# A change to a kernel

A Trainium2 kernel in raw Bass. Each change is traced through the code before it is run; then its result is given, and at the end why.

## The inputs

From the reference program:

~~~python
D_MODEL = 1024
BATCH = 1
SEQ = 2048
DEPTH = 2
CHUNK = 64
HEAD_DIM = 64
RMS_EPS = 1e-6
ATTN_SCALE = HEAD_DIM ** -0.5
A_HEADS = 4
A_V_DIM = 2 * HEAD_DIM
A_QK = A_HEADS * 2 * HEAD_DIM
A_WIDTH = A_HEADS * A_V_DIM
A_Q_BLOCK = 128
B_HEADS = 8
B_KV_HEADS = 2
B_GROUP = B_HEADS // B_KV_HEADS
B_WIDTH = B_HEADS * HEAD_DIM
B_KV = B_KV_HEADS * HEAD_DIM
WINDOW = 128
WINDOW_CHUNKS = WINDOW // CHUNK
T5_BUCKETS = 32
T5_MAX_DIST = 128
C_HEADS = 16
C_WIDTH = C_HEADS * HEAD_DIM
C_LEFT_CHUNKS = 8
C_BAND = (C_LEFT_CHUNKS + 1) * CHUNK
C_REL_CLIP = 128
EVEN_SIZES = (A_QK, A_QK, A_WIDTH, A_WIDTH, B_WIDTH, B_KV, B_KV, B_WIDTH)
EVEN_IN = 2 * A_QK + 2 * A_WIDTH + 2 * B_WIDTH + 2 * B_KV
EVEN_OUT = A_WIDTH + B_WIDTH
ODD_IN = 4 * C_WIDTH
N_EVEN = (DEPTH + 1) // 2
N_ODD = DEPTH // 2
kernel_name = 'chunk_causal_hybrid_diffattn_swa_chunkattn'
_drawn_inputs = setup_inputs
def setup_inputs(seed: int = 0) -> dict:
    key = jax.random.key(seed)
    ks = jax.random.split(key, 12)
    def nrm(k, shape, scale):
        return jax.random.normal(k, shape, jnp.float32) * scale
    return {
        'x': nrm(ks[0], (BATCH, SEQ, D_MODEL), 1.0),
        'norm_g': 1.0 + nrm(ks[1], (DEPTH, D_MODEL), 0.02),
        'final_g': 1.0 + nrm(ks[2], (D_MODEL,), 0.02),
        't5_table': nrm(ks[3], (T5_BUCKETS, A_HEADS + B_HEADS), 0.2),
        'w_in_even': nrm(ks[4], (N_EVEN, D_MODEL, EVEN_IN), D_MODEL ** -0.5),
        'w_out_even': nrm(ks[5], (N_EVEN, EVEN_OUT, D_MODEL), EVEN_OUT ** -0.5),
        'lam_params': nrm(ks[6], (N_EVEN, 4, HEAD_DIM), 0.1),
        'subln_g': 1.0 + nrm(ks[7], (N_EVEN, A_V_DIM), 0.02),
        'sinks': nrm(ks[8], (N_EVEN, B_HEADS), 0.5),
        'w_in_odd': nrm(ks[9], (N_ODD, D_MODEL, ODD_IN), D_MODEL ** -0.5),
        'w_out_odd': nrm(ks[10], (N_ODD, C_WIDTH, D_MODEL), C_WIDTH ** -0.5),
        'c_rel_bias': nrm(ks[11], (N_ODD, C_HEADS, 2 * C_REL_CLIP + 1), 0.2),
    }
def setup_inputs(seed=0):
    import zlib
    import numpy as np
    out = dict(_drawn_inputs(seed))
    spreads = {}
    factors = {'norm_g': 4.019, 'final_g': 7.758, 'subln_g': 8.0, 'sinks': 64.0, 'c_rel_bias': 7.612}
    for name, (base, spread) in spreads.items():
        noise = np.random.default_rng([zlib.crc32(name.encode()), seed]).standard_normal(out[name].shape)
        drawn = base * np.exp(spread * noise) if base else spread * noise
        out[name] = jnp.asarray(drawn.astype(out[name].dtype))
    for name, factor in factors.items():
        out[name] = (out[name] * factor).astype(out[name].dtype)
    return out
~~~

## The kernel

This version passes the check below. Parts that the changes do not touch are left out, as marked.

~~~python
from contextlib import ExitStack
import concourse.bass as bass
from concourse import mybir
F32 = mybir.dt.float32
F32R = mybir.dt.float32r
ALU = mybir.AluOpType
ACT = mybir.ActivationFunctionType
AX = mybir.AxisListType
P = 128
SEQ, D = 2048, 1024
KC = D // P
TILES = SEQ // P
BLK = 512
NBLK = SEQ // BLK
TPB = BLK // P
HD = 64
EPS = 1e-6
SCALE = HD ** -0.5
A_HEADS, B_HEADS, B_GROUP, C_HEADS = 4, 8, 4, 16
# ... lines 20 to 24 left out
NEAR = 2 * P
REL = 383
SLAB = 256
WMAX = 320
# ... lines 29 to 51 left out
class Stage:
    def __init__(self, nc, ctx, name, before=None):
        self.nc, self.ctx, self.name, self.before = nc, ctx, name, before
        self.semaphores = []
    def clear_before(self, eng):
        for sem in self.before.semaphores if self.before else []:
            eng.sem_clear(sem)
    def sb(self, name, shape, dt=F32):
        return self.ctx.enter_context(self.nc.sbuf_tensor(f"{self.name}_{name}", shape, dt))
    def ps(self, name, shape):
        return self.ctx.enter_context(self.nc.psum_tensor(f"{self.name}_{name}", shape, F32))
    def sem(self, name):
        self.semaphores.append(self.ctx.enter_context(self.nc.semaphore(f"{self.name}_{name}")))
        return self.semaphores[-1]
    def sems(self, name, n):
        return [self.sem(f"{name}{i}") for i in range(n)]
def prepare(nc, before, keep, src, scr):
    with ExitStack() as ctx:
        st = Stage(nc, ctx, "prep", before)
# ... lines 71 to 77 left out
        row_a = st.sb("row_a", [A_HEADS, REL])
# ... lines 79 to 81 left out
        loaded, stored = st.sem("loaded"), st.sem("stored")
# ... lines 83 to 85 left out
        def _(sp):
# ... lines 87 to 91 left out
            sp.dma_start(lam_sb[:, :, :], src["lam_params"].partition_broadcast(P)[:, 0]).then_inc(loaded, 16)
            sp.dma_start(keep["sink"][:, :], src["sinks"].partition_broadcast(P)[:, 0]).then_inc(loaded, 16)
            sp.wait_ge(rows_set, 3)
            sp.dma_start(scr["row_a"], row_a[:, :]).then_inc(stored, 16)
            sp.dma_start(scr["row_b"], row_b[:, :]).then_inc(stored, 16)
            sp.dma_start(scr["row_c"], row_c[:, :]).then_inc(stored, 16)
            sp.wait_ge(stored, 48)
        @block.gpsimd
        def _(pool):
            st.clear_before(pool)
            nc.gpsimd.memset(keep["ident"][:, :], 0.0).then_inc(ident_set, 1)
# ... lines 103 to 105 left out
            nc.gpsimd.memset(keep["flip"][:, :], 0.0).then_inc(ident_set, 1)
# ... lines 107 to 114 left out
        def _(dve):
# ... lines 116 to 120 left out
            dve.wait_ge(loaded, 96)
# ... lines 122 to 130 left out
            nc.vector.tensor_scalar(row_a[:, :], row_a[:, :], tab_a[:, far:far + 1], -1.0, ALU.subtract, ALU.mult).then_inc(rows_set, 1)
            nc.vector.tensor_scalar(row_b[:, :], row_b[:, :], -1.0, None, ALU.mult).then_inc(rows_set, 1)
            nc.vector.tensor_scalar(row_c[:, :], row_c[:, :], tab_c[:, 0:1], -1.0, ALU.subtract, ALU.mult).then_inc(rows_set, 1)
            link(nc.vector.tensor_scalar(keep["sink"][:, :], keep["sink"][:, :], -1.0, None, ALU.mult))
            nc.vector.tensor_scalar(keep["sub_g"][:, :], sub_g[:, :], 1.0 - LAM_INIT, None, ALU.mult)
            dve.wait_ge(exps_set, 1)
            link(nc.vector.tensor_tensor(keep["nlam"][:, :], edots[:, 1:2], edots[:, 0:1], ALU.subtract))
            link(nc.vector.tensor_scalar(keep["nlam"][:, :], keep["nlam"][:, :], -LAM_INIT, None, ALU.add))
        return st
def project(nc, before, name, keep, x_dram, g_dram, w_dram, qk, gates, v_cols, qh, ql, gt, v_dram):
    with ExitStack() as ctx:
        st = Stage(nc, ctx, name, before)
        h_hi = st.sb("h_hi", [P, KC, SEQ], F32R)
        h_lo = st.sb("h_lo", [P, KC, SEQ], F32R)
        w_raw = st.sb("w_raw", [P, KC * WMAX])
        w_hi = st.sb("w_hi", [P, 2, KC * WMAX], F32R)
        w_lo = st.sb("w_lo", [P, 2, KC * WMAX], F32R)
        hi_out = st.sb("hi_out", [P, 2, BLK], F32R)
        lo_out = st.sb("lo_out", [P, 2, BLK], F32R)
# ... lines 150 to 152 left out
        g_sb = st.sb("g", [P, D])
        ssq, mean, root, inv = (st.sb(x, [P, TILES]) for x in ("ssq", "mean", "root", "inv"))
        turned = [st.ps(f"turned{i}", [P, KC, P]) for i in range(2)]
        acc = [st.ps(f"acc{i}", [P, BLK]) for i in range(4)]
        g_loaded = st.sem("g_loaded")
        x_buf = [x_sb[:, 0, :], x_sb[:, 1, :], f_out[:, :, :].rearrange("p a b -> p (a b)")]
        x_loaded = st.sems("x_loaded", 3)
        norm = g_dram is not None
        sq_done, mean_done, root_done, inv_done, xn_done, turned_done, h_hi_done, h_lo_done = (
            st.sem(x) for x in ("sq_done", "mean_done", "root_done", "inv_done", "xn_done", "turned_done", "h_hi_done", "h_lo_done"))
        w_loaded, w_hi_done, w_lo_done = (st.sem(x) for x in ("w_loaded", "w_hi_done", "w_lo_done"))
        mm_done, act_done, dve_done = (st.sem(x) for x in ("mm_done", "act_done", "dve_done"))
        stored_a, stored_b = st.sems("stored_a", 2), st.sems("stored_b", 2)
        held_pool = st.sem("held_pool")
        w_v = w_dram.rearrange("(c p) n -> p c n", p=P)
        x_v = x_dram.rearrange("(t p) d -> t p d", p=P)
        groups = []
        for factor, turns, col, col_step, row, row_step, n in qk:
            groups.append((turns, [(("qk", factor), [(col + j * SLAB, col_step, min(SLAB, n * P - j * SLAB))],
# ... lines 172 to 202 left out
        def act_unit(act, slab, v, du_, k, turn):
            kind, parts, _ = slab
            buf = v % 2
            act.wait_ge(mm_done, v + 1 + du_ * turn)
            if v >= 2:
                act.wait_ge(dve_done, v - 1 + du_ * turn)
                act.wait_ge(stored_a[buf], 16 * (v // 2) + 8 * du_ * turn)
            ps = acc[v % 4]
            if kind[0] == "qk":
                nc.scalar.activation(hi_out[:, buf, :], ps[:, :], ACT.Copy, scale=kind[1]).then_inc(act_done, 1)
            elif kind == "gate":
                nc.scalar.activation(sig[:, buf, :], ps[:, :], ACT.Sigmoid).then_inc(act_done, 1)
            else:
                n = sum(p[2] for p in parts) // 2
                nc.scalar.activation(f_out[:, buf, 0:n], ps[:, 0:n], ACT.Copy).then_inc(act_done, 1)
        def dve_unit(dve, slab, v, du_, k, turn):
            kind, parts, _ = slab
            buf = v % 2
            dve.wait_ge(act_done, v + 1 + du_ * turn)
            if v >= 2:
                dve.wait_ge(stored_a[buf], 16 * (v // 2) + 8 * du_ * turn)
                dve.wait_ge(stored_b[buf], 16 * (v // 2) + 8 * du_ * turn)
            ps = acc[v % 4]
            if kind[0] == "qk":
                nc.vector.scalar_tensor_tensor(out=lo_out[:, buf, :], in0=ps[:, :], scalar=kind[1], in1=hi_out[:, buf, :].bitcast(F32),
                                               op0=ALU.mult, op1=ALU.subtract).then_inc(dve_done, 1)
            elif kind == "gate":
                nc.vector.tensor_tensor(f_out[:, buf, :], ps[:, :], sig[:, buf, :], ALU.mult).then_inc(dve_done, 1)
            else:
                n = sum(p[2] for p in parts) // 2
                nc.vector.tensor_copy(f_out[:, buf, n:2 * n], ps[:, n:2 * n]).then_inc(dve_done, 1)
        @block.gpsimd
        def _(pool):
            st.clear_before(pool)
            def body(slab, s, ds_, u, du_, turn, before):
# ... lines 238 to 240 left out
                at = 0
                for first, step, width in slab[1]:
                    pool.dma_start(w_raw[:, 0:KC * n].rearrange("p (c n) -> p c n", c=KC)[:, :, at:at + width],
                                   w_v[:, :, bass.ds(first + step * turn, width)]).then_inc(w_loaded, 16 * (2 // len(slab[1])))
# ... lines 245 to 247 left out
                if s >= 2:
                    pool.wait_ge(mm_done, u - before + du_ * turn)
                pool.wait_ge(w_loaded, 32 * (s + 1) + 32 * ds_ * turn)
                stand(pool, held_pool)
                nc.gpsimd.tensor_copy(w_hi[:, s % 2, 0:KC * n], w_raw[:, 0:KC * n]).then_inc(w_hi_done, 1)
                pool.wait_ge(w_hi_done, s + 1 + ds_ * turn)
                nc.gpsimd.tensor_tensor(w_lo[:, s % 2, 0:KC * n], w_raw[:, 0:KC * n], w_hi[:, s % 2, 0:KC * n].bitcast(F32),
                                        ALU.subtract).then_inc(w_lo_done, 1)
            each_slab(pool, body)
        @block.sync
        def _(sp):
            if norm:
                sp.dma_start(g_sb[:, :], g_dram.partition_broadcast(P)).then_inc(g_loaded, 16)
            def store(slab, v, du_, k, turn):
                kind, parts, (row, row_step) = slab
                buf = v % 2
                if kind[0] == "qk":
                    chunks = parts[0][2] // P
                    b, c = divmod(k, chunks)
                    rows = bass.ds(row + c * P + row_step * turn, P)
                    sp.wait_ge(act_done, v + 1 + du_ * turn)
                    sp.dma_start(qh[rows, b * BLK:(b + 1) * BLK], hi_out[:, buf, :].bitcast(F32)).then_inc(stored_a[buf], 16)
                    sp.wait_ge(dve_done, v + 1 + du_ * turn)
                    sp.dma_start(ql[rows, b * BLK:(b + 1) * BLK], lo_out[:, buf, :].bitcast(F32)).then_inc(stored_b[buf], 16)
                elif kind == "gate":
                    b, c = divmod(k, 2)
                    rows = bass.ds(row + c * P + row_step * turn, P)
                    sp.wait_ge(dve_done, v + 1 + du_ * turn)
                    for part, sem in enumerate((stored_a[buf], stored_b[buf])):
                        at = part * BLK // 2
                        sp.dma_start(gt[rows, b * BLK + at:b * BLK + at + BLK // 2], f_out[:, buf, at:at + BLK // 2]).then_inc(sem, 16)
                else:
                    n = sum(p[2] for p in parts) // 2
                    sp.wait_ge(dve_done, v + 1 + du_ * turn)
                    for part, sem in enumerate((stored_a[buf], stored_b[buf])):
                        sp.dma_start(v_dram[k * P:(k + 1) * P, bass.ds(row + part * n + row_step * turn, n)],
                                     f_out[:, buf, part * n:(part + 1) * n]).then_inc(sem, 16)
            for t in range(TILES):
# ... lines 286 to 295 stand in the diff
                    for k in range(units_of(slab)):
                        store(slab, u + k, du_, k, turn)
            each_slab(sp, body)
            for sem in stored_a + stored_b:
                sp.wait_ge(sem, 16 * (total_units // 2))
        @block.scalar
        def _(act):
            first = groups[0][1][0]
# ... lines 304 to 310 left out
            act.wait_ge(w_loaded, 32)
            nc.scalar.activation(w_hi[:, 0, 0:n], w_raw[:, 0:n], ACT.Copy).then_inc(w_hi_done, 1)
            for t in range(TILES + 1):
                if norm and t < TILES:
                    act.wait_ge(mean_done, t + 1)
                    nc.scalar.activation(root[:, t:t + 1], mean[:, t:t + 1], ACT.Sqrt).then_inc(root_done, 1)
                    if t + 1 < TILES:
                        square(t + 1)
# ... lines 319 to 327 stand in the diff
                        act_unit(act, slab, u + k, du_, k, turn)
            each_slab(act, body)
        @block.vector
        def _(dve):
            first = groups[0][1][0]
# ... lines 333 to 344 left out
            for t in range(TILES + 1):
                if norm and t < TILES:
# ... lines 347 to 349 left out
                    nc.vector.scalar_tensor_tensor(out=x_buf[t % 3], in0=x_buf[t % 3], scalar=inv[:, t:t + 1],
                                                   in1=g_sb[:, :], op0=ALU.mult, op1=ALU.mult).then_inc(xn_done, 1)
                    if t + 1 < TILES:
                        mean_square(t + 1)
                if t == 0:
                    dve.wait_ge(w_hi_done, 1)
                    nc.vector.tensor_tensor(w_lo[:, 0, 0:n], w_raw[:, 0:n], w_hi[:, 0, 0:n].bitcast(F32), ALU.subtract).then_inc(w_lo_done, 1)
                if t >= 1:
# ... lines 358 to 366 stand in the diff
                        dve_unit(dve, slab, u + k, du_, k, turn)
            each_slab(dve, body)
        @block.tensor
        def _(pe):
            def transposes(t):
                if norm:
                    pe.wait_ge(xn_done, t + 1)
                else:
                    pe.wait_ge(x_loaded[t % 3], 16 * (t // 3 + 1))
                if t >= 2:
                    pe.wait_ge(h_lo_done, t - 1)
                for c in range(KC):
                    last = nc.tensor.transpose(turned[t % 2][:, c, :], x_buf[t % 3][:, c * P:(c + 1) * P], keep["ident"][:, :])
                last.then_inc(turned_done, 1)
            def body(slab, s, ds_, u, du_, turn, before):
                kind, parts, _ = slab
                n = sum(p[2] for p in parts)
# ... lines 384 to 392 stand in the diff
                    if v >= 4:
# ... lines 394 to 399 stand in the diff
                            if kind == "v":
                                last = nc.tensor.matmul(acc[v % 4][:, 0:n], ht[:, c, k * P:(k + 1) * P], wt[:, half, c * n:(c + 1) * n], **flags)
                            else:
                                b, cc = divmod(k, n // P)
                                last = nc.tensor.matmul(acc[v % 4][:, :], wt[:, half, c * n + cc * P:c * n + (cc + 1) * P],
                                                        ht[:, c, b * BLK:(b + 1) * BLK], **flags)
# ... lines 406 to 414 stand in the diff
        k_sb = [[st.sb(f"k{b}{m}", [P, SEQ], F32R) for m in range(2)] for b in range(2)]
        q_sb = [[[st.sb(f"q{b}{m}{s}", [P, SEQ], F32R) for s in range(2)] for m in range(2)] for b in range(2)]
        v_sb = st.sb("v", [P, 2, TILES, P])
        bias = st.sb("bias", [P, A_HEADS, BLK])
        prob = [[st.sb(f"prob{b}{m}", [P, SEQ]) for m in range(2)] for b in range(2)]
        prob_t = st.sb("prob_t", [P, 2, SEQ])
        bias_raw = prob[1][1][:, 0:A_HEADS * NEAR].rearrange("p (h j) -> p h j", h=A_HEADS)
# ... lines 422 to 434 left out
        head_loaded = [st.sems(f"head_loaded{b}_", NBLK) for b in range(2)]
        bias_loaded, flipped, bias_made, mask_set, chain = (st.sem(x) for x in ("bias_loaded", "flipped", "bias_made", "mask_set", "chain"))
        qk_done, max_done, exp_done, diff_done, turned_done, prob_t_done, pv_done, out_done, sq_done = (
            st.sem(x) for x in ("qk_done", "max_done", "exp_done", "diff_done", "turned_done", "prob_t_done", "pv_done", "out_done", "sq_done"))
        mean_done, root_done, norm_done, norm_turned, norm_out, stored = (
            st.sem(x) for x in ("mean_done", "root_done", "norm_done", "norm_turned", "norm_out", "stored"))
# ... lines 441 to 443 left out
        part = 0
        for g, (h, i) in enumerate(steps):
            for m in range(2):
# ... lines 447 to 449 left out
                for end in cuts:
                    parts[g, m].append((part, at, end - at))
                    at = end
                    part += 1
        turns = {}
        group = 0
        for g, (h, i) in enumerate(steps):
            turns[g] = []
            for at in range(0, i + 1, TPB):
                turns[g].append((group, at, min(TPB, i + 1 - at)))
                group += 1
        G = len(steps)
# ... lines 462 to 469 stand in the diff
                    sp.wait_ge(pv_done, TILES * (h - 1))
                for n in range(NBLK):
                    cols = slice(n * BLK, (n + 1) * BLK)
                    loaded = head_loaded[b][n]
                    for m in range(2):
                        q_at = (2 * h + m) * HD
                        k_at = A_W + q_at
                        for part_, at, other in ((scr["qh"], 0, HD), (scr["ql"], HD, 0)):
                            sp.dma_start(k_sb[b][m][at:at + HD, cols].bitcast(F32), part_[k_at:k_at + HD, cols]).then_inc(loaded, 16)
                            sp.dma_start(q_sb[b][m][0][at:at + HD, cols].bitcast(F32), part_[q_at:q_at + HD, cols]).then_inc(loaded, 16)
                            sp.dma_start(q_sb[b][m][1][other:other + HD, cols].bitcast(F32), part_[q_at:q_at + HD, cols]).then_inc(loaded, 16)
                    sp.dma_start(v_sb[:, b, n * TPB:(n + 1) * TPB, :],
                                 scr["v0"][cols, h * P:(h + 1) * P].rearrange("(t p) c -> p t c", p=P)).then_inc(loaded, 16)
            for h in range(A_HEADS):
                sp.wait_ge(norm_out, NBLK * (h + 1))
                sp.dma_start(scr["ot"][h * P:(h + 1) * P, :], prob[h // 2][h % 2][:, :]).then_inc(stored, 16)
            sp.wait_ge(stored, 16 * A_HEADS)
        @block.gpsimd
        def _(pool):
            st.clear_before(pool)
            nc.gpsimd.memset(bias[:, :, 0:BLK - NEAR], 0.0).then_inc(mask_set, 1)
            pool.wait_ge(mask_set, 1)
            pool.wait_ge(bias_made, A_HEADS // 2)
            nc.gpsimd.memset(bias[0:HD, :, BLK - HD:BLK], MASKED).then_inc(mask_set, 1)
        @block.tensor
        def _(pe):
            def qk(g, m, k):
# ... lines 497 to 499 left out
                if m == 0 and k == 0 and i % TPB == 0:
                    pe.wait_ge(head_loaded[h % 2][i // TPB], 16 * LOADS * (h // 2 + 1))
                n, at, tiles = parts[g, m][k]
# ... lines 503 to 509 left out
            def transposes(g, k):
                if k >= len(turns[g]):
                    return
                n, at, tiles = turns[g][k]
                pe.wait_ge(diff_done, n + 1)
                if n >= 2:
                    pe.wait_ge(prob_t_done, n - 1)
                for t in range(tiles):
                    last = nc.tensor.transpose(turned[n % 2][:, t * P:(t + 1) * P], prob[g % 2][0][:, (at + t) * P:(at + t + 1) * P], keep["ident"][:, :])
                last.then_inc(turned_done, 1)
            def pv(g, k):
# ... lines 521 to 523 left out
                n, at, tiles = turns[g][k]
                pe.wait_ge(prob_t_done, n + 1)
                if k == 0 and g >= 1:
                    pe.wait_ge(out_done, g)
                for t in range(at, at + tiles):
# ... lines 529 to 535 stand in the diff
            for g in range(G + 2):
                for k in range(NBLK if g < G else 0):
                    qk(g, 0, k)
                for k in range(NBLK if g >= 2 else 0):
# ... lines 540 to 544 left out
            for n in range(A_HEADS * NBLK):
                pe.wait_ge(norm_done, TPB * (n + 1))
# ... lines 547 to 552 left out
        def _(dve):
# ... lines 554 to 558 left out
            def maxima(g, m):
# ... lines 560 to 572 left out
                n, at, tiles = parts[g, m][-1]
# ... lines 574 to 577 left out
            def difference(g):
# ... lines 579 to 585 left out
                for n, at, tiles in turns[g]:
                    cols = slice(at * P, (at + tiles) * P)
# ... lines 588 to 613 left out
        def _(act):
# ... lines 615 to 625 left out
            def leave(g):
                if g >= 2:
                    act.wait_ge(pv_done, g - 1)
                for n, at, tiles in turns[g]:
                    act.wait_ge(turned_done, n + 1)
                    nc.scalar.activation(prob_t[:, g % 2, at * P:(at + tiles) * P], turned[n % 2][:, 0:tiles * P], ACT.Copy).then_inc(prob_t_done, 1)
# ... lines 632 to 646 left out
            nc.scalar.activation(root[:, :], mean[:, :], ACT.Sqrt).then_inc(root_done, 1)
            for n in range(A_HEADS * NBLK):
                h, b = divmod(n, NBLK)
                act.wait_ge(norm_turned, n + 1)
                nc.scalar.activation(prob[h // 2][h % 2][:, b * BLK:(b + 1) * BLK], turned[n % 2][:, :], ACT.Copy,
                                     scale=keep["sub_g"][:, 0:1]).then_inc(norm_out, 1)
        return st
def band_attn(nc, before, name, keep, scr, heads, back, q_row, k_row, group, v_dram, bias_row, o_row, sinks, w_dram, w_hi, w_lo):
    with ExitStack() as ctx:
        st = Stage(nc, ctx, name, before)
        k_sb = [st.sb(f"k{b}", [P, SEQ], F32R) for b in range(2)]
        q_sb = [[st.sb(f"q{b}{s}", [P, SEQ], F32R) for s in range(2)] for b in range(2)]
        v_sb = st.sb("v", [P, 2, TILES, HD])
        WIDE = (back + 1) * P
        SPARE = 1 if sinks else 0
        bias_all = st.sb("bias_all", [P, heads, NEAR + SPARE])
        bias_raw = st.sb("bias_raw", [P, heads, NEAR])
# ... lines 664 to 673 left out
        HALVES = 2
        HALF = SEQ // HALVES
        head_loaded = [st.sems(f"head_loaded{b}_", HALVES) for b in range(2)]
        bias_loaded, flipped, bias_made, bias_masked, bias_set, chain = (
            st.sem(x) for x in ("bias_loaded", "flipped", "bias_made", "bias_masked", "bias_set", "chain"))
        qk_done, max_done, exp_done, zero_set, scaled, turned_done, prob_t_done, pv_done, o_done = (
            st.sem(x) for x in ("qk_done", "max_done", "exp_done", "zero_set", "scaled", "turned_done", "prob_t_done", "pv_done", "o_done"))
        stored = st.sems("stored", 2)
        held_pool, held_dve = st.sem("held_pool"), st.sem("held_dve")
        W_PART = D // (heads // 2)
        w_raw = st.sb("w_raw", [P, KC, W_PART])
        w_loaded, w_hi_done, w_lo_done = (st.sem(x) for x in ("w_loaded", "w_hi_done", "w_lo_done"))
        w_v = w_dram.rearrange("(c p) n -> p c n", p=P)
        LOADS = 7
        LAG_T, LAG_V = 3, 4
        MASKS = 4 if sinks else 3
        PERIOD = 2 * TILES
        G = heads * TILES
        BLOCKS = PERIOD // TPB
# ... lines 693 to 699 left out
                step(G + k, 0)
        def width(k):
            return min(k % TILES, back) + 1
# ... lines 703 to 710 stand in the diff
                cols_v = bass.ds(h // group * HD + 2 * HD * turn, HD)
                for n in range(HALVES):
                    cols = slice(n * HALF, (n + 1) * HALF)
                    loaded = head_loaded[b][n]
                    for part, at, other in ((scr["qh"], 0, HD), (scr["ql"], HD, 0)):
                        sp.dma_start(k_sb[b][at:at + HD, cols].bitcast(F32), part[rows_k, cols]).then_inc(loaded, 16)
                        sp.dma_start(q_sb[b][0][at:at + HD, cols].bitcast(F32), part[rows_q, cols]).then_inc(loaded, 16)
                        sp.dma_start(q_sb[b][1][other:other + HD, cols].bitcast(F32), part[rows_q, cols]).then_inc(loaded, 16)
                    sp.dma_start(v_sb[:, b, n * HALF // P:(n + 1) * HALF // P, :],
                                 v_dram[cols, cols_v].rearrange("(t p) c -> p t c", p=P)).then_inc(loaded, 16)
            def store(h, turn):
                rows = bass.ds(o_row + h * HD + 2 * HD * turn, HD)
                for b in range(NBLK):
                    n = h * NBLK + b
                    sp.wait_ge(o_done, n + 1 + BLOCKS * turn)
                    sp.dma_start(scr["ot"][rows, b * BLK:(b + 1) * BLK], o_out[:, n % 2, :]).then_inc(stored[n % 2], 16)
# ... lines 727 to 740 left out
            for b in range(2):
                sp.wait_ge(stored[b], 16 * heads * NBLK // 2)
        @block.gpsimd
        def _(pool):
# ... lines 745 to 753 left out
            pool.wait_ge(bias_made, heads // 2)
# ... lines 755 to 760 left out
            def pick(h, turn):
                if h >= 2 or not isinstance(turn, int):
                    pool.wait_ge(max_done, TILES * (h - 1) + PERIOD * turn)
                stand(pool, held_pool)
                nc.gpsimd.tensor_copy(bias[:, h % 2, WIDE - NEAR:WIDE + SPARE], bias_all[:, bass.ds(h + 2 * turn, 1), :]).then_inc(bias_set, 1)
            def weights(turn):
                cols = bass.ds(turn * W_PART, W_PART)
# ... lines 768 to 782 left out
            pool.wait_ge(w_lo_done, heads // 2)
        @block.tensor
        def _(pe):
            def step(k, turn):
                first = isinstance(turn, int)
                base = PERIOD * turn
                if k < G:
                    b, i, w = k // TILES % 2, k % TILES, width(k)
                    if i * P % HALF == 0:
                        pe.wait_ge(head_loaded[b][i * P // HALF], 16 * LOADS * (1 + turn))
                    if k >= 2 or not first:
                        pe.wait_ge(max_done if sinks else exp_done, k - 1 + base)
# ... lines 795 to 812 left out
                if k >= LAG_V or not first:
# ... lines 814 to 816 left out
                    if j % TPB == 0 and (n >= 2 or not first):
                        pe.wait_ge(o_done, n - 1 + BLOCKS * turn)
                    w = width(j)
                    for t in range(w):
                        tile = j % TILES - w + 1 + t
# ... lines 822 to 828 stand in the diff
                bank = turned[:, n % 2 * BLK:(n % 2 + 1) * BLK]
                nc.tensor.matmul(bank, keep["flip"][:, :], bias_raw[:, 2 * n:2 * n + 2, :], start=True, stop=True).then_inc(flipped, 1)
            pe.wait_ge(bias_made, heads // 2)
            if sinks:
# ... lines 833 to 835 left out
        def _(dve):
            for n in range(heads // 2):
                dve.wait_ge(flipped, n + 1)
                bank = turned[:, n % 2 * BLK:(n % 2 + 1) * BLK]
                nc.vector.tensor_copy(bias_all[:, 2 * n:2 * n + 2, 0:NEAR], bank.rearrange("p (h j) -> p h j", h=2)).then_inc(bias_made, 1)
# ... lines 841 to 846 left out
            def step(k, turn):
                first = isinstance(turn, int)
                base = PERIOD * turn
                def link(ins):
                    count["n"] += 1
                    ins.then_inc(chain, 1)
                    dve.wait_ge(chain, count["n"] + LINKS * (turn - 1 if not first else 0))
                if k < G:
                    b, i, w, j = k // TILES % 2, k % TILES, width(k), k % 4
                    s_ps = logits[k % 2]
                    if i == 0:
                        dve.wait_ge(bias_set, k // TILES + 1 + 2 * turn)
# ... lines 859 to 884 left out
        def _(act):
            def step(k, turn):
                first = isinstance(turn, int)
# ... lines 888 to 914 left out
def output(nc, before, name, keep, scr, x_dram, w_hi, w_lo, y_dram, norm_dram, gain_dram):
    with ExitStack() as ctx:
        st = Stage(nc, ctx, name, before)
        o_sb = st.sb("o", [P, 2, KC, BLK])
        g_sb = st.sb("g", [P, 2, KC, BLK])
# ... lines 920 to 924 left out
        gain = st.sb("gain", [P, D])
        ssq, mean, root, inv = (st.sb(x, [P, TILES]) for x in ("ssq", "mean", "root", "inv"))
        acc = [st.ps(f"acc{i}", [P, BLK]) for i in range(4)]
        junk = st.ps("junk", [P, D])
        gain_loaded = st.sem("gain_loaded")
# ... lines 930 to 935 stand in the diff
        block = ctx.enter_context(nc.Block())
        @block.gpsimd
        def _(pool):
            st.clear_before(pool)
        @block.sync
        def _(sp):
            def load_block(b):
# ... lines 943 to 950 stand in the diff
                sp.dma_start(x_sb[:, t % 2, :], x_v[t]).then_inc(x_loaded[t % 2], 16)
            load_block(0)
            load_x(0)
# ... lines 954 to 966 left out
            for s in n_stored + (y_stored if y_v is not None else []):
                sp.wait_ge(s, 16 * TILES // 2)
        @block.scalar
        def _(act):
            def hi(t):
# ... lines 972 to 975 left out
                nc.scalar.activation(m_hi[:, t % 2, :, :], o_sb[:, t // TPB % 2, :, tokens], ACT.Copy).then_inc(hi_done, 1)
# ... lines 977 to 987 left out
        def _(dve):
            links = [0]
            def link(ins):
                links[0] += 1
# ... lines 992 to 1000 stand in the diff
                dve.wait_ge(hi_done, t + 1)
                nc.vector.tensor_tensor(m_lo[:, t % 2, :, :], m, m_hi[:, t % 2, :, :].bitcast(F32), ALU.subtract).then_inc(lo_done, 1)
            split(0)
            dve.wait_ge(gain_loaded, 16)
            for t in range(TILES):
# ... lines 1006 to 1012 left out
                for half in range(2):
                    u = 2 * t + half
                    dve.wait_ge(mm_done, u + 1)
                    cols = slice(half * BLK, (half + 1) * BLK)
                    nc.vector.tensor_tensor(y_sb[:, t % 2, cols], acc[u % 4][:, :], x_sb[:, t % 2, cols], ALU.add).then_inc(y_done, 1)
# ... lines 1018 to 1040 left out
A_W = A_HEADS * 2 * HD
# ... lines 1042 to 1046 left out
def trunk(nc, src, out):
    scr = {name: nc.dram_tensor(f"scr_{name}", shape, dt, kind="Internal").ap() for name, shape, dt in (
        ("qh", (2 * C_W, SEQ), F32), ("ql", (2 * C_W, SEQ), F32), ("gt", (D, SEQ), F32), ("ot", (D, SEQ), F32),
        ("v0", (SEQ, A_W + B_KV), F32), ("v1", (SEQ, C_W), F32), ("x1", (SEQ, D), F32), ("xn", (SEQ, D), F32),
        ("row_a", (A_HEADS, REL), F32), ("row_b", (B_HEADS, REL), F32), ("row_c", (C_HEADS, REL), F32))}
    with ExitStack() as ctx:
        keep = {name: ctx.enter_context(nc.sbuf_tensor(f"keep_{name}", shape, F32)) for name, shape in (
            ("ident", [P, P]), ("flip", [P, P]), ("sink", [P, B_HEADS]), ("sub_g", [P, 1]), ("nlam", [P, 1]))}
        x, norm_g = src["x"][0], src["norm_g"]
        stage = prepare(nc, None, keep, src, scr)
        def out_weights(name):
            return [mid.enter_context(nc.sbuf_tensor(f"{name}_{part}", [P, KC, D], F32R)) for part in ("hi", "lo")]
        stage = project(nc, stage, "p0", keep, x, norm_g[0], src["w_in_even"][0],
                        qk=[(-SCALE, 1, 0, 0, 0, 0, 4), (1.0, 1, A_W, 0, A_W, 0, 4), (-SCALE, 1, 4 * A_W, 0, 2 * A_W, 0, 4),
                            (1.0, 1, BK_COL, 0, 3 * A_W, 0, 1)],
                        gates=[(2, 3 * A_W, BG_COL - 3 * A_W, 0, A_W, 4)],
                        v_cols=[(1, [([(2 * A_W, 0, WMAX)], (0, 0)),
                                     ([(2 * A_W + WMAX, 0, A_W - WMAX), (BV_COL, 0, B_KV)], (WMAX, 0))])],
                        qh=scr["qh"], ql=scr["ql"], gt=scr["gt"], v_dram=scr["v0"])
        stage = diff_attn(nc, stage, keep, scr)
        with ExitStack() as mid:
            w_hi, w_lo = out_weights("w_out0")
            stage = band_attn(nc, stage, "b", keep, scr, B_HEADS, 1, 2 * A_W, 3 * A_W, B_GROUP, scr["v0"][:, A_W:], "row_b", A_W, True,
                              src["w_out_even"][0], w_hi, w_lo)
            stage = output(nc, stage, "o0", keep, scr, x, w_hi, w_lo, scr["x1"], scr["xn"], norm_g[1])
        stage = project(nc, stage, "p1", keep, scr["xn"], None, src["w_in_odd"][0],
                        qk=[(-SCALE, 1, 0, 0, 0, 0, 4), (-SCALE, 1, 2 * SLAB, 0, 2 * SLAB, 0, 4), (1.0, 2, C_W, 2 * SLAB, C_W, 2 * SLAB, 4)],
                        gates=[(2, 3 * C_W, 2 * SLAB, 0, 2 * SLAB, 4)],
                        v_cols=[(2, [([(2 * C_W, 2 * SLAB, SLAB)], (0, 2 * SLAB)), ([(2 * C_W + SLAB, 2 * SLAB, SLAB)], (SLAB, 2 * SLAB))])],
                        qh=scr["qh"], ql=scr["ql"], gt=scr["gt"], v_dram=scr["v1"])
        with ExitStack() as mid:
            w_hi, w_lo = out_weights("w_out1")
            stage = band_attn(nc, stage, "c", keep, scr, C_HEADS, 4, 0, C_W, 1, scr["v1"], "row_c", 0, False,
                              src["w_out_odd"][0], w_hi, w_lo)
            stage = output(nc, stage, "o1", keep, scr, scr["x1"], w_hi, w_lo, None, out, src["final_g"])
NAMES = ("x", "norm_g", "final_g", "t5_table", "w_in_even", "w_out_even", "lam_params",
         "subln_g", "sinks", "w_in_odd", "w_out_odd", "c_rel_bias")
def kernel(**inputs):
    import numpy as np
    import concourse.bacc as bacc
    from concourse.bass_utils import run_bass_kernel_spmd
    nc = bacc.Bacc("TRN2", target_bir_lowering=False, num_devices=1)
    arrays = {f"in_{name}": np.ascontiguousarray(inputs[name]) for name in NAMES}
    src = {name: nc.dram_tensor(f"in_{name}", arrays[f"in_{name}"].shape, F32, kind="ExternalInput").ap() for name in NAMES}
# ... lines 1091 to 1094 left out
~~~

## The check

Each version is built for the chip and then run in the instruction-level simulator with its race detector on. The run must end, and the outputs must be finite and agree with the reference within bounds. A version can fail by a data race, a semaphore race, a deadlock, NaN or inf, wrong values, a read of memory that it has not written, or a refusal by the build. The simulator fills memory that was never written with NaN and refuses most reads of bytes that still belong to an earlier tile. The race detector takes semaphore waits and drains, with what follows from them, as order. Queue order serves between TensorE's matmuls and transposes, except in the row-tile case below; on another engine it does not order a compute instruction's write after an earlier compute instruction's read, whatever the distance. It also counts as data races, when nothing orders them, two engines on one PSUM bank and 32-partition quadrant, reads included; two matmuls from different row tiles of one tiling mode into one bank and quadrant; and two Pool instructions in which different Q7 cores both read or both write the same 16 partitions, the cores being counted from each operand's start partition. A wait on an engine's compute instruction covers its earlier compute instructions. Most reads of SBUF or PSUM bytes last written under another tensor's name are refused, padding included.

## Change 1, to the kernel above

~~~diff
--- before.py
+++ after.py
@@ -286,10 +286,9 @@
                 if t >= 3:
                     sp.wait_ge(turned_done, t - 2)
                 sp.dma_start(x_buf[t % 3], x_v[t]).then_inc(x_loaded[t % 3], 16)
-                if t >= TPB and t % TPB == 2:
-                    for k in range(t // TPB * 2 - 2, t // TPB * 2):
-                        store(groups[0][1][0], k, 0, k, 0)
-            for k in range(2 * NBLK - 2, 2 * NBLK):
+                if t >= 2 * TPB and t % 2 == 0:
+                    store(groups[0][1][0], t // 2 - TPB, 0, t // 2 - TPB, 0)
+            for k in range(2 * NBLK - TPB, 2 * NBLK):
                 store(groups[0][1][0], k, 0, k, 0)
             def body(slab, s, ds_, u, du_, turn, before):
                 if s > 0:
@@ -319,9 +318,10 @@
                 if t >= 1:
                     act.wait_ge(turned_done, t)
                     nc.scalar.activation(h_hi[:, :, (t - 1) * P:t * P], turned[(t - 1) % 2][:, :, :], ACT.Copy).then_inc(h_hi_done, 1)
-                if t >= TPB and t % TPB == 0:
-                    for k in range(t // TPB * 2 - 2, t // TPB * 2):
-                        act_unit(act, first, k, 0, k, 0)
+                if t > TPB and t % 2 == 0:
+                    act_unit(act, first, t // 2 - 3, 0, t // 2 - 3, 0)
+            for k in range(TILES // 2 - 2, 2 * NBLK):
+                act_unit(act, first, k, 0, k, 0)
             def body(slab, s, ds_, u, du_, turn, before):
                 if s > 0:
                     for k in range(units_of(slab)):
@@ -358,9 +358,10 @@
                     dve.wait_ge(h_hi_done, t)
                     hi = h_hi[:, :, (t - 1) * P:t * P].bitcast(F32)
                     nc.vector.tensor_tensor(h_lo[:, :, (t - 1) * P:t * P], turned[(t - 1) % 2][:, :, :], hi, ALU.subtract).then_inc(h_lo_done, 1)
-                if t >= TPB and t % TPB == 0:
-                    for k in range(t // TPB * 2 - 2, t // TPB * 2):
-                        dve_unit(dve, first, k, 0, k, 0)
+                if t > TPB and t % 2 == 0:
+                    dve_unit(dve, first, t // 2 - 3, 0, t // 2 - 3, 0)
+            for k in range(TILES // 2 - 2, 2 * NBLK):
+                dve_unit(dve, first, k, 0, k, 0)
             def body(slab, s, ds_, u, du_, turn, before):
                 if s > 0:
                     for k in range(units_of(slab)):
@@ -384,9 +385,10 @@
                 half = s % 2
                 for k in range(units_of(slab)):
                     v = u + k
+                    if v == 0 and s == 0:
+                        for t in range(TPB):
+                            transposes(t)
                     if s == 0 and k % 2 == 0:
-                        for t in range(k // 2 * TPB, (k // 2 + 1) * TPB):
-                            transposes(t)
                         pe.wait_ge(h_lo_done, (k // 2 + 1) * TPB)
                     if k == 0:
                         pe.wait_ge(w_lo_done, s + 1 + ds_ * turn)
@@ -394,6 +396,8 @@
                         pe.wait_ge(dve_done, v - 3 + du_ * turn)
                     step = 0
                     for c in range(KC):
+                        if s == 0 and c % (KC // 2) == 1 and TPB + 2 * k < TILES:
+                            transposes(TPB + 2 * k + c // (KC // 2))
                         for wt, ht in ((w_hi, h_hi), (w_hi, h_lo), (w_lo, h_hi)):
                             flags = dict(start=step == 0, stop=step == 3 * KC - 1)
                             step += 1
@@ -406,9 +410,9 @@
                     last.then_inc(mm_done, 1)
             each_slab(pe, body)
         return st
-def toeplitz(row_dram, head):
-    one = row_dram[head:head + 1, 0:1]
-    return bass.AP(tensor=one.tensor, offset=one.offset, ap=[[1, P], [1, NEAR]])
+def toeplitz(row_dram, heads):
+    one = row_dram[0:1, 0:1]
+    return bass.AP(tensor=one.tensor, offset=one.offset, ap=[[1, P], [REL, heads], [1, NEAR]])
 def diff_attn(nc, before, keep, scr):
     with ExitStack() as ctx:
         st = Stage(nc, ctx, "a", before)
@@ -462,8 +466,7 @@
         block = ctx.enter_context(nc.Block())
         @block.sync
         def _(sp):
-            for h in range(A_HEADS):
-                sp.dma_start(bias_raw[:, h, :], toeplitz(scr["row_a"], h)).then_inc(bias_loaded, 16)
+            sp.dma_start(bias_raw, toeplitz(scr["row_a"], A_HEADS)).then_inc(bias_loaded, 16)
             for h in range(A_HEADS):
                 b = h % 2
                 if h >= 2:
@@ -529,7 +532,7 @@
                     last = nc.tensor.matmul(o_ps[:, :], prob_t[:, g % 2, t * P:(t + 1) * P], v_sb[:, h % 2, t, :], start=t == 0, stop=t == i)
                 if k == len(turns[g]) - 1:
                     last.then_inc(pv_done, 1)
-            pe.wait_ge(bias_loaded, 16 * A_HEADS)
+            pe.wait_ge(bias_loaded, 16)
             for n in range(A_HEADS // 2):
                 nc.tensor.matmul(turned[n % 2][:, :], keep["flip"][:, :], bias_raw[:, 2 * n:2 * n + 2, :], start=True, stop=True).then_inc(flipped, 1)
             pe.wait_ge(bias_made, A_HEADS // 2)
@@ -703,8 +706,7 @@
         block = ctx.enter_context(nc.Block())
         @block.sync
         def _(sp):
-            for h in range(heads):
-                sp.dma_start(bias_raw[:, h, :], toeplitz(scr[bias_row], h)).then_inc(bias_loaded, 16)
+            sp.dma_start(bias_raw[:, :, :], toeplitz(scr[bias_row], heads)).then_inc(bias_loaded, 16)
             def load(h, b, turn):
                 rows_q = bass.ds(q_row + h * HD + 2 * HD * turn, HD)
                 rows_k = bass.ds(k_row + h // group * HD + 2 * HD * turn, HD)
@@ -822,7 +824,7 @@
                         last = nc.tensor.matmul(o_ps[n % 2][:, j % TPB * P:(j % TPB + 1) * P], v_sb[:, j // TILES % 2, tile, :],
                                                 prob_t[:, j % 2, t * P:(t + 1) * P], start=t == 0, stop=t == w - 1)
                     last.then_inc(pv_done, 1)
-            pe.wait_ge(bias_loaded, 16 * heads)
+            pe.wait_ge(bias_loaded, 16)
             for n in range(heads // 2):
                 if n >= 2:
                     pe.wait_ge(bias_made, n - 1)
@@ -930,6 +932,7 @@
         blk_loaded, x_loaded, y_stored, n_stored = (st.sems(x, 2) for x in ("blk_loaded", "x_loaded", "y_stored", "n_stored"))
         mixed, hi_done, lo_done, mm_done, y_done = (st.sem(x) for x in ("mixed", "hi_done", "lo_done", "mm_done", "y_done"))
         sq_done, mean_done, root_done, inv_done, normed = (st.sem(x) for x in ("sq_done", "mean_done", "root_done", "inv_done", "normed"))
+        PIECES = TPB
         ot = scr["ot"].rearrange("(c p) t -> p c t", p=P)
         gt = scr["gt"].rearrange("(c p) t -> p c t", p=P)
         x_v, y_v, n_v = (None if d is None else d.rearrange("(t p) d -> t p d", p=P) for d in (x_dram, y_dram, norm_dram))
@@ -943,8 +946,10 @@
                 if b >= 2:
                     sp.wait_ge(mixed, TPB * (b - 1))
                     sp.wait_ge(lo_done, TPB * (b - 1))
-                for buf, part in ((o_sb, ot), (g_sb, gt)):
-                    sp.dma_start(buf[:, b % 2, :, :], part[:, :, b * BLK:(b + 1) * BLK]).then_inc(blk_loaded[b % 2], 16)
+                n = BLK // PIECES if b == 0 else BLK
+                for at in range(0, BLK, n):
+                    for buf, part in ((o_sb, ot), (g_sb, gt)):
+                        sp.dma_start(buf[:, b % 2, :, at:at + n], part[:, :, b * BLK + at:b * BLK + at + n]).then_inc(blk_loaded[b % 2], 16)
             def load_x(t):
                 if t >= 2:
                     sp.wait_ge(y_done, 2 * (t - 1))
@@ -992,9 +997,11 @@
                 ins.then_inc(inv_done, 1)
                 dve.wait_ge(inv_done, links[0])
             def split(t):
-                if t % TPB == 0:
-                    b = t // TPB
-                    dve.wait_ge(blk_loaded[b % 2], 32 * (b // 2 + 1))
+                b = t // TPB
+                if b == 0:
+                    dve.wait_ge(blk_loaded[0], 32 * (t + 1))
+                elif t % TPB == 0:
+                    dve.wait_ge(blk_loaded[b % 2], 32 * (b // 2 + (1 if b % 2 else PIECES)))
                 tokens = slice(t % TPB * P, (t % TPB + 1) * P)
                 m = o_sb[:, t // TPB % 2, :, tokens]
                 nc.vector.tensor_tensor(m, m, g_sb[:, t // TPB % 2, :, tokens], ALU.mult).then_inc(mixed, 1)
~~~

### Trace

1. Hunks in order.
- Project SP: the first slab's stores move to even t from 8, one unit each, with a tail for units 4..7.
- Project Act and DVE: units move to even t from 6, with a tail for 6..7.
- Project PE: transposes 0..3 come first, the rest are interleaved into units 0..5 (`turned`, `acc`, `h_hi`, `h_lo`).
- `toeplitz`: gains a heads dimension. diff_attn and band_attn load `bias_raw` with one DMA and wait for 16.
- Output: `PIECES = 4`, block 0 loaded in four pieces, and new `blk_loaded` waits in `split`.

2. Project PE, first trips. `if v == 0 and s == 0` runs transposes(0..3), then `h_lo_done` 4 is awaited. KC is 8, so `c % 4 == 1` holds at c=1 and c=5. Unit 0 issues transposes 4 and 5, unit 1 issues 6 and 7, and unit 5 issues 14 and 15. Unit 6 gives 16 < 16, which is false. Every tile is turned once. Before unit 2 the wait is `h_lo_done` 8, and tiles 0..7 have been transposed by then. Block coverage closes.

3. Does interleaving damage an accumulation group? `turned` is [P, 8, 128] fp32, two banks each, and `acc` is one bank each: 2*2 + 4 = 8 banks. The transposes write other banks than `acc[v % 4]`, and the Trainium skill's PSUM page confines a first_mm clear to its own bank and quadrants. The open group keeps its bits.

4. Is there a cycle among PE, Act and DVE? Act at t=6 first copies tile 5, waiting for `turned_done` 6, which unit 0 supplies at c=5. Then act_unit 0 waits for `mm_done` 1, the end of the same unit. DVE at t=6 normalises tile 6, does h_lo of tile 5, then runs unit 0. Unit 1 on PE needs `xn_done` 7 for transposes(6), issued before DVE's unit 0, and `h_lo_done` 5. transposes(7) needs `xn_done` 8 from DVE t=7, after DVE unit 0, and PE has already finished unit 0. No cycle in the first trips.

5. Middle trips with SP. At Act t=10, unit 2 wants `stored_a[0]` 16. Store 0 stands on SP at t=8, after the load of x 8, and waits for `dve_done` 1 from DVE t=6. x 9 is issued after store 0 and is needed by the prefetch at t=8, later than t=6. x 11 follows store 1, which needs DVE's unit at t=8, and is needed at t=10. PE unit 4 waits for `dve_done` 1, long satisfied. Last trips: t=16 runs unit 5 with `stored_a[1]` 32, from stores 1 and 3 (SP t=10 and t=14). The tail units 6 and 7 need stores 4 and 5, which SP issues after its loop. Units 0..7 appear once on each engine. With `norm` false, transposes wait on `x_loaded[t % 3]` and the same chain holds. The project hunks come out clean.

6. Does the SP store read `hi_out` before it is overwritten? act_unit still waits for `stored_a[buf]` 16*(v//2), and store v+2 cannot be issued before act_unit v+2 has run. So that count has one meaning. The alias `x_buf[2]` on `f_out` is untouched by this slab, whose kind is "qk".

7. `toeplitz`: offset of row 0, pattern `[[1, P], [REL, heads], [1, NEAR]]`. The largest index is 127 + (heads-1)*383 + 255 = (heads-1)*383 + 382, the last element of a (heads, 383) tensor. Overlapping reads concern the source only, and the DMA page allows a source to repeat. The destination [P, heads, 256] names each element once with partitions in dim 0. Descriptors are 128*heads, at most 2048, over 16 engines, far below 65,535. One DMA adds 16, so `pe.wait_ge(bias_loaded, 16)` is the full count. Both bias sites hold.

8. Output, block 0. n = 512/4 = 128, so `load_block(0)` issues eight DMAs: o and g for at = 0, 128, 256, 384. All end in `.then_inc(blk_loaded[b % 2], 16)`, hence all on `blk_loaded[0]`, total 128. For b=0 no wait stands between them. `split(0)` then executes `dve.wait_ge(blk_loaded[0], 32 * (t + 1))`, that is 32, and reads `o_sb[:, 0, :, 0:128]` and the matching `g_sb`.

9. Can 32 be reached otherwise than by the first pair? The Trainium skill's DMA page says that completion is not FIFO per issuing engine, that engines finish independently, and that when DMAs in flight share one semaphore a wait for an early multiple can pass on the later DMA's increments; it asks for one semaphore per in-flight slot. Here 16 of 32 may come from piece 0's o DMA and the rest from pieces 1..3 while piece 0's g is still landing. So 32, 64 and 96 can each be met by different increments, and only 128 is unambiguous. Nothing printed orders the eight DMAs: they sit on the SP queue back to back.

10. How did the old code avoid this? It had two DMAs on `blk_loaded[0]` and a wait for 32, the total outstanding. Block 2 then came only after `mixed` 4, itself after that wait. The piecewise count loses this property for t = 0, 1, 2.

11. Remaining counts. b=1: 32*(0+1) = 32 on `blk_loaded[1]`, two DMAs. b=2: 32*(1+4) = 160 = 128 + 32, and its load waits for `mixed` 4 and so after split(3)'s wait for 128. b=3: 32*(1+1) = 64. These totals agree. Act's `hi` reads after the multiply; its wait line is left out, though it reads the product and not the DMA.

12. Weighing. Project and bias changes trace through without a fault. The fault is in the first output stage: eight unordered DMAs on one semaphore with partial-count waits of 32, 64 and 96. It stands on every schedule as a wait that different increments can satisfy. The possible overlap of the DVE read with a DMA still writing `o_sb` or `g_sb` is the consequence, a data race second in rank. The forecast is a semaphore race on `blk_loaded[0]`.

Verdict before the run: it fails with a semaphore race (chance of passing: 5 in 100).

### Result

The version failed with a semaphore race.

~~~text
SemaphoreRace: DVE (I-13244) waits for semaphore $185 o0_blk_loaded0 >= 32, which can be met by SP (I-12997) (incremented it to 16), SP (I-12998) (incremented it to 32) and also by SP (I-13003) (incremented it to 112), SP (I-13004) (incremented it to 128): on hardware the wait may pass after either.
~~~

## Trying a fix

Step 9 found this. The printed waiter is `split(0)` on `o0_blk_loaded0 >= 32`; I-12997/I-12998 fit piece 0's `o_sb` and `g_sb` loads, I-13003/I-13004 piece 3's. The repair needs one semaphore per piece, awaited at its full 32, which keeps all pieces in flight.

~~~diff
--- before.py
+++ after.py
@@ -934,4 +934,5 @@
         sq_done, mean_done, root_done, inv_done, normed = (st.sem(x) for x in ("sq_done", "mean_done", "root_done", "inv_done", "normed"))
         PIECES = TPB
+        piece_loaded = st.sems("piece_loaded", PIECES)
         ot = scr["ot"].rearrange("(c p) t -> p c t", p=P)
         gt = scr["gt"].rearrange("(c p) t -> p c t", p=P)
@@ -950,5 +951,6 @@
                 for at in range(0, BLK, n):
                     for buf, part in ((o_sb, ot), (g_sb, gt)):
-                        sp.dma_start(buf[:, b % 2, :, at:at + n], part[:, :, b * BLK + at:b * BLK + at + n]).then_inc(blk_loaded[b % 2], 16)
+                        loaded = piece_loaded[at // n] if b == 0 else blk_loaded[b % 2]
+                        sp.dma_start(buf[:, b % 2, :, at:at + n], part[:, :, b * BLK + at:b * BLK + at + n]).then_inc(loaded, 16)
             def load_x(t):
                 if t >= 2:
@@ -1000,7 +1002,7 @@
                 b = t // TPB
                 if b == 0:
-                    dve.wait_ge(blk_loaded[0], 32 * (t + 1))
+                    dve.wait_ge(piece_loaded[t], 32)
                 elif t % TPB == 0:
-                    dve.wait_ge(blk_loaded[b % 2], 32 * (b // 2 + (1 if b % 2 else PIECES)))
+                    dve.wait_ge(blk_loaded[b % 2], 32 * ((b + 1) // 2))
                 tokens = slice(t % TPB * P, (t % TPB + 1) * P)
                 m = o_sb[:, t // TPB % 2, :, tokens]
~~~

Each piece semaphore gets only its two increments, so 32 has one meaning. Blocks 1, 2 and 3 wait for 32, 32 and 64; block 2 still follows `mixed` 4, hence all four pieces. Risks are four more semaphores per output stage, which `clear_before` covers through `st.sems`, a wait in a left-out line, and faults in the later stages `p1`, `c` and `o1` that the first message hid. The traced counts there hold, so a pass is likely. Chance of passing: 88 in 100.

The patched version stopped with an error in the simulator.

~~~text
RuntimeError: Attempt to update semaphore #119 o1_inv_done but it's being used by a software dma
~~~

### A second try, on top of the first

The first fault is gone: the run got past `o0` and stopped in `o1`. The first cause was right, but its patch brought the new error. `o0_blk_loaded0` was $185, while `o1_inv_done`, created later, is #119, so semaphore numbers are handed out again as stages end. `piece_loaded` took four more in `o0`, before `p1`, `c` and `o1` drew theirs. That likely moved `inv_done`, which compute instructions increment, onto a number that a Pool DMA had used; the printed users are the `w_loaded` of `project`. The unpatched kernel has no such clash, so this repair adds no semaphore. Two pieces can be in flight, one on each `blk_loaded`. SP must wait for the earlier piece on a semaphore before issuing the next there, and before block 1, which shares `blk_loaded[1]`.

~~~diff
--- before.py
+++ after.py
@@ -934,5 +934,4 @@
         sq_done, mean_done, root_done, inv_done, normed = (st.sem(x) for x in ("sq_done", "mean_done", "root_done", "inv_done", "normed"))
         PIECES = TPB
-        piece_loaded = st.sems("piece_loaded", PIECES)
         ot = scr["ot"].rearrange("(c p) t -> p c t", p=P)
         gt = scr["gt"].rearrange("(c p) t -> p c t", p=P)
@@ -948,8 +947,12 @@
                     sp.wait_ge(mixed, TPB * (b - 1))
                     sp.wait_ge(lo_done, TPB * (b - 1))
+                if b == 1:
+                    sp.wait_ge(blk_loaded[1], 16 * PIECES)
                 n = BLK // PIECES if b == 0 else BLK
                 for at in range(0, BLK, n):
+                    loaded = blk_loaded[(b + at // n) % 2]
+                    if at >= 2 * n:
+                        sp.wait_ge(loaded, 32 * (at // n // 2))
                     for buf, part in ((o_sb, ot), (g_sb, gt)):
-                        loaded = piece_loaded[at // n] if b == 0 else blk_loaded[b % 2]
                         sp.dma_start(buf[:, b % 2, :, at:at + n], part[:, :, b * BLK + at:b * BLK + at + n]).then_inc(loaded, 16)
             def load_x(t):
@@ -1002,7 +1005,7 @@
                 b = t // TPB
                 if b == 0:
-                    dve.wait_ge(piece_loaded[t], 32)
+                    dve.wait_ge(blk_loaded[t % 2], 32 * (t // 2 + 1))
                 elif t % TPB == 0:
-                    dve.wait_ge(blk_loaded[b % 2], 32 * ((b + 1) // 2))
+                    dve.wait_ge(blk_loaded[b % 2], 32 * (PIECES // 2 + (b + 1) // 2))
                 tokens = slice(t % TPB * P, (t % TPB + 1) * P)
                 m = o_sb[:, t // TPB % 2, :, tokens]
~~~

No semaphore is added, so the numbers return to those of the passing kernel. Pieces 0 to 3 give 32, 32, 64, 64 on alternating semaphores; blocks 1, 2 and 3 give 96, 96 and 128. Every later increment follows an SP wait for the counted ones, or `mixed` 4 or 8. SP's new waits need only DMAs already issued, so no cycle arises. A left-out wait and the rest of `o1` remain the risk. Chance of passing: 91 in 100.

The patched version passed the check.

The pass confirms the per-semaphore totals and that no semaphore clash remains; it was not run on a chip. The patch cures the fault. It also shows that the first try's "needs one semaphore per piece" was too strong: two semaphores serve, once SP waits before it reuses one. It keeps four pieces but gives up overlap: at most two of block 0's pieces are in flight, and block 1's load waits for pieces 1 and 3. Which stage's Pool DMA held #119 is a guess, as the numbering is not printed and `band_attn`'s weight loads stand in left-out lines. That the four added semaphores moved the number is inferred too; the pass without them agrees with it. `output` serves both stages, so no other place needs mending. No hunk was tested alone.

## Why change 1 failed

The deciding rule is on the DMA page: completions are not FIFO, and a DMA in flight on a shared semaphore can fill an earlier count. Before the change block 0 added exactly 32, the whole outstanding total, and block 2 came only after `mixed` reached 4.

The second message gives its own rule: a semaphore in use by a software DMA, one issued from Pool, may not be updated by other instructions. The DMA page likewise asks for a dedicated semaphore. With numbers handed out again, four more semaphores per output stage can turn a harmless reuse into a clash.

The page reports stale reads from the first fault on trn2, so a chip could multiply `o_sb` or `g_sb` bytes that have not landed. No chip run of this kernel is shown.

The trace in hindsight. The forecast was right, and by the real cause. Steps 8 and 9 decided it. The message confirms this for 32; for 64 and 96 it rests on the same rule.

Step 12 names only the first output stage, where the message stopped; `output` also builds `o1` from the same lines, so the same waits stand there. The recounted figures hold: unit 2 at t=10, 160 for block 2, 64 for block 3, eight PSUM banks, 2048 descriptors.

Step 11 rested on a left-out line for the wait in `hi`.

The second-ranked fault, a DVE read overlapping a landing DMA, is absent from the patched version, where each wait covers both DMAs of its piece. That version keeps the interleaved transposes and the single `toeplitz` loads, so its pass agrees with steps 2 to 7, though it tests none of them alone and settles nothing about a chip.

To carry over. When one DMA load is cut into pieces that are waited for one by one, check for each wait that every increment which it does not count is ordered after the wait, or after the increments that it counts. Pieces in flight together that are waited for one by one need a semaphore each; where semaphores are reused, count the added ones too, or let the issuing engine wait before it issues the next piece on the same semaphore.
